# A change to a kernel

A Trainium2 kernel in raw Bass. Each change is traced through the code before it is run; then its result is given, and at the end why.

## The inputs

From the reference program:

~~~python
D_MODEL = 1024
BATCH = 1
SEQ = 512
DEPTH = 1
DEC_BATCH = 8
DEC_SEQ = 1
PAST_LEN = 1024
PAGE_SIZE = 128
MIX_WIDTH = D_MODEL
MLA_WIDTH = D_MODEL // 2
POOL_WIDTH = MIX_WIDTH - MLA_WIDTH
MLA_HEADS = 4
V_HEAD = MLA_WIDTH // MLA_HEADS
QK_NOPE = 128
QK_ROPE = 64
Q_LORA = 384
KV_LORA = 256
MLA_SCALE = (QK_NOPE + QK_ROPE) ** -0.5
Q_BLOCK = 128
POOL_WINDOWS = (2, 4, 8, 16)
POOL_GROUPS = len(POOL_WINDOWS)
POOL_GROUP_W = POOL_WIDTH // POOL_GROUPS
POOL_STATE = max(POOL_WINDOWS) - 1
N_MEM = 256
MEM_HEADS = 4
MEM_HEAD_DIM = D_MODEL // MEM_HEADS
MEM_SCALE = MEM_HEAD_DIM ** -0.5
D_FF = -(-8 * D_MODEL // (3 * 256)) * 256
IN_WIDTH = Q_LORA + KV_LORA + QK_ROPE + POOL_WIDTH
ROPE_THETA = 10000.0
EPS = 1e-6
kernel_name = "hymba_mla_pool_memxattn_step"
~~~

The reference program's inputs, by name, type and shape:

~~~text
x_prompt: float32 [1, 512, 1024]
x_sample: float32 [8, 1, 1024]
mem_prompt: float32 [1, 256, 1024]
cache_kv_latent: float32 [1, 80, 128, 256]
cache_k_rope: float32 [1, 80, 128, 64]
cache_pool: float32 [1, 8, 15, 512]
cache_mem_k: float32 [1, 8, 256, 4, 256]
cache_mem_v: float32 [1, 8, 256, 4, 256]
page_table: int32 [8, 8]
norm_mix: float32 [1, 1024]
w_in: float32 [1, 1024, 1216]
q_norm: float32 [1, 384]
w_uq: float32 [1, 384, 768]
kv_norm: float32 [1, 256]
w_uk: float32 [1, 256, 4, 128]
w_uv: float32 [1, 256, 4, 128]
w_pool: float32 [1, 4, 128, 128]
pool_scale: float32 [1, 512]
w_out: float32 [1, 1024, 1024]
norm_x: float32 [1, 1024]
mem_norm: float32 [1, 1024]
w_xq: float32 [1, 1024, 1024]
w_mk: float32 [1, 1024, 1024]
w_mv: float32 [1, 1024, 1024]
w_xo: float32 [1, 1024, 1024]
norm_ffn: float32 [1, 1024]
w_gate: float32 [1, 1024, 2816]
w_up: float32 [1, 1024, 2816]
w_down: float32 [1, 2816, 1024]
norm_final: float32 [1024]
~~~

## The kernel

This version passes the check below. Parts that the changes do not touch are left out, as marked.

~~~python
from contextlib import ExitStack
import numpy as np
import concourse.bass as bass
from concourse import mybir
F32 = mybir.dt.float32
F32R = mybir.dt.float32r
I32 = mybir.dt.int32
U32 = mybir.dt.uint32
ALU = mybir.AluOpType
ACT = mybir.ActivationFunctionType
AX = mybir.AxisListType.X
P = 128
D = 1024
KD = D // P
TP = 512
NB = 8
T = TP + NB
TH = T // 2
HALF = [(0, TH), (TH, T)]
PROMPT = [(0, TH), (TH, TP)]
NH = 4
QL, KVL, RP, PW = 384, 256, 64, 512
# ... lines 23 to 25 left out
PAGE, NPG = 128, 8
NPHYS = 80
TPP = PAGE * NPG // P
# ... lines 29 to 33 left out
NST = 15
EPS = 1e-6
MLA_SCALE = float(QH) ** -0.5
MEM_SCALE = float(MD) ** -0.5
BIG = -3.0e38
G_MIX, G_X, G_FFN, G_FIN, G_MEM, G_PS, G_Q, G_KV = 0, 8, 16, 24, 32, 40, 44, 47
NG = 49
NC_CONST = 3 * P + 2 * T + 4 * 16 + 1 + NB
SQ = 32
RAW, SPL = 2, 3
RING = 7
IN_TILES = [("ckv", 0), ("ckv", 1), ("krx",), ("cq", 0), ("cq", 1), ("cq", 2), ("up", 3), ("up", 2), ("up", 1), ("up", 0)]
S_IN = 0
# ... lines 47 to 50 left out
S_UVS = S_UV + 1
S_OUT = S_UVS + 1
# ... lines 53 to 62 left out
        self.at = {k: n for n, k in enumerate(keys)}
        assert len(self.at) == len(keys)
    def __getitem__(self, key):
        return self.at[key]
# ... lines 67 to 77 stand in the diff
            o += [("ssq", "nkv", f) for f in (0, 1)]
        if m == 7:
            o += [("ssq", "nq")]
# ... lines 81 to 115 left out
    for j in range(NF):
        o += [("g", j, 0), ("g", j, 1), ("u", j, 0), ("u", j, 1)]
        if j == 0:
            o += [("ssq", "nf", f) for f in (0, 1)]
    for m in range(KD):
        o += [("d", m, f) for f in (0, 1)]
        if m == 5:
            o += [("y", t, 0) for t in range(5)]
# ... lines 124 to 133 stand in the diff
    o += [("ms", "nkv", f) for f in (0, 1)] + [("c", r, f) for f in (0, 1) for r in (0, 1)]
    o += [("up", g, f) for g in (3, 2, 1) for f in (0, 1)]
    o += [("ms", "nq"), ("rq",), ("pm", 3)]
# ... lines 137 to 161 left out
        o += [("xo3", m, f) for f in (0, 1)]
        if m in (5, 6):
            o += [("y", t, m - 5) for t in range(5)]
# ... lines 165 to 171 stand in the diff
    o += [("c", r, f) for f in (0, 1) for r in (0, 1)]
    o += [("pm", 3), ("pm", 2)]
    for h in range(NH):
# ... lines 175 to 203 left out
ROOTS = ["n1", "nkv", "nq", "mem", "nx", "nf", "nz"]
def in_value(m, f):
    return IN_TILES[m] + (f,)
# ... lines 207 to 213 stand in the diff
    "y": lambda t, k: ("y", t, k),
}
def build(nc, a, consts, outs):
    (y_p, y_s, o_kvp, o_krp, o_poolp, o_mk, o_mv, o_kvs, o_krs, o_pools) = outs
    BANK, VAL, SPLIT = Order(bank_order()), Order(val_order()), Order(split_order())
    ctx = ExitStack()
    with ctx:
        base = -(-nc.sbuf_base // 64) * 64
        RB = T * 4
# ... lines 223 to 228 left out
        def at(name, shape, dt, offset):
            return nc.alloc_sbuf_tensor_at(name, [P] + shape, dt, offset=offset)
        def keep(name, shape, dt=F32):
            return at(name, shape, dt, take(4 * int(np.prod(shape))))
        xT = keep("xT", [KD, T])
# ... lines 234 to 236 left out
        ident = keep("ident", [P])
        perm = keep("perm", [P])
        mask = keep("mask", [P])
# ... lines 240 to 243 left out
        ones = keep("ones", [P])
        fold = keep("fold", [SQ])
        gT = keep("gT", [64])
        o_rstd = where["at"]
        rstd = keep("rstd", [T])
        rstd_kv = keep("rstd_kv", [T])
        acc = keep("acc", [T])
        sq = keep("sq", [TH])
        o_tmp = where["at"]
        tmp = keep("tmp", [4, TH])
        rq = keep("rq", [4 + NB])
        q_scale = keep("q_scale", [4])
# ... lines 256 to 265 stand in the diff
        row_ids = keep("row_ids", [NB], U32)
        own_c = keep("own_c", [2, NB, NH])
        srow = keep("srow", [16])
        b0 = take(16 * RB)
        B_hi = at("B_hi", [KD, T], F32R, b0)
        B_lo = at("B_lo", [KD, T], F32R, b0 + KD * RB)
        a0 = take(16 * RB)
# ... lines 273 to 287 left out
        wukT = keep("wukT", [NH, KVL])
# ... lines 289 to 295 left out
        x_nat = at("x_nat", [5, D], F32, o_ring)
# ... lines 297 to 309 left out
        krx = at("krx", [T], F32, o_ol + 3 * RB)
        kn_hi = at("kn_hi", [NH, TP], F32R, b0)
        kn_lo = at("kn_lo", [NH, TP], F32R, b0 + 8192)
        qr = at("qr", [NH, T], F32R, b0 + 16384)
        o_b3 = b0 + 16384 + 4 * RB
        pm_hi = [A_hi[:, 4 + g, :] for g in range(4)]
# ... lines 316 to 321 stand in the diff
        smp_nat = at("smp_nat", [KVL + RP], F32, o_b3 + 5120)
        NK = (KVL + RP) // SQ
        G16 = (P // SQ) * NH
# ... lines 325 to 328 left out
        cp_T = at("cp_T", [4, NB * NST], F32, o_pool)
        copies = at("copies", [P // SQ, P // SQ, SQ], F32, o_pool + TPP * RP * 4)
# ... lines 331 to 339 left out
        S = at("S", [TPP, SQ], F32, o_s)
# ... lines 341 to 390 left out
        y_first = at("y_first", [1], F32, o_tmp + 128)
        squared = at("squared", [4, 512], F32, b0 + 6 * D * 4)
        ps = ctx.enter_context(nc.psum_tensor("ps", [P, 8, 512], F32))
        accO = ps[:, RING]
        accS = ps[:, RING, KVL:KVL + TPP * SQ]
        def sem(name):
            return ctx.enter_context(nc.semaphore(name))
# ... lines 398 to 401 left out
        down_used = sem("down_used")
        val = sem("val")
        hi, lo = sem("hi"), sem("lo")
# ... lines 405 to 412 stand in the diff
        c_in = [sem(f"c_in{b}") for b in range(NB)]
        own_set = sem("own_set")
        fold_set = sem("fold_set")
# ... lines 416 to 420 left out
        mask_made = sem("mask_made")
        qrs_set = sem("qrs_set")
        copies_made = sem("copies_made")
# ... lines 424 to 437 left out
        kv_st = sem("kv_st")
        y_st = sem("y_st")
        g_row_in = sem("g_row_in")
# ... lines 441 to 446 stand in the diff
            n = BANK[key]
            eng.wait_ge(bank_full[n % RING], n // RING + 1)
            return ps[:, n % RING]
# ... lines 450 to 460 stand in the diff
            elif key[0] == "sc":
                eng.wait_ge(part_set, key[1] + 1)
            else:
                eng.wait_ge(bank_free[BANK[key] % RING], free_count[key])
        def frees(ins, key):
            assert key in free_count
            ins.then_inc(bank_free[BANK[key] % RING], 1)
        w_in, w_uq, w_uv = a["w_in"][0], a["w_uq"][0], a["w_uv"][0]
        def columns(w, c0, k0=0, k1=KD, n=P):
# ... lines 470 to 474 left out
        for c0 in in_cols:
# ... lines 476 to 501 left out
        def used(eng, s):
            if s >= S_DOWN:
# ... lines 504 to 506 left out
                else:
                    eng.wait_ge(down_used, 2 * m + part + 1)
# ... lines 509 to 527 left out
        def w(s, k, c0=0, n=P):
            o = k * slots[s][1] + c0
            return whi[:, s % SPL, o:o + n], wlo[:, s % SPL, o:o + n]
# ... lines 531 to 536 left out
        def store_y(eng, t):
            n = rows_of(t)
            dst = y_p[0, t * P:(t + 1) * P, :] if t < 4 else y_s.rearrange("b t d -> (b t) d")
            eng.dma_start(dst, x_rows[0:n, t, :]).then_inc(y_st, 16)
        block = ctx.enter_context(nc.Block())
        @block.sync
        def _(sp):
            def load_w(s):
                if s >= RAW:
                    sp.wait_ge(w_lo, 2 * (s - RAW + 1))
                k, n, parts = slots[s]
# ... lines 548 to 570 stand in the diff
            for i in range(NPG):
                rows = slice(i * P // NPG, (i + 1) * P // NPG)
# ... lines 573 to 579 stand in the diff
                sp.dma_start(m_nat[:, t, :], a["mem_prompt"][0, t * P:(t + 1) * P, :]).then_inc(mem_in, 16)
            for s in range(S_OUT + 3, S_XO + 2):
                load_w(s)
            full(sp, ("xq", KD - 1, 1))
            for n in range(2 * NB):
                if K3 <= n < NB + K3:
                    freed(sp, ("qb", n - K3, 1))
                elif n >= K3:
                    sp.wait_ge(v_used, n - K3 - NB + 1)
                src = a["cache_mem_k" if n < NB else "cache_mem_v"][0, n % NB]
                sp.dma_start(kv_ring[:, n % K3, :, :], src.rearrange("(p m) h d -> p m (h d)", m=2)).then_inc(kv_in[n % K3], 16)
            for s in range(S_XO + 2, NSLOT):
                load_w(s)
                if s == S_DOWN + 6:
                    full(sp, ("u", NF - 1, 1))
                    sp.dma_start(g_row[:, :], a["norm_final"].rearrange("(o d) -> o d", o=1).to_broadcast([P, D])).then_inc(g_row_in, 16)
            for t in range(0, 5, 2):
                sp.wait_ge(val, VAL["yout", t] + 1)
                store_y(sp, t)
            sp.wait_ge(stored, 16 * 7)
            sp.wait_ge(kv_st, 32)
            sp.wait_ge(y_st, 80)
        @block.gpsimd
        def _(gp):
            steps, done = [0], [0]
            def step(ins):
                steps[0] += 1
                ins.then_inc(gp_step, 1)
                gp.wait_ge(gp_step, steps[0])
# ... lines 609 to 621 stand in the diff
                        x = at_(c)[:, c0:c1]
                        if c == 0:
                            step(gp.tensor_tensor(acc[:, c0:c1], x, x, ALU.mult))
                        else:
                            step(gp.tensor_tensor(sq[:, :], x, x, ALU.mult))
                            ins = gp.tensor_tensor(acc[:, c0:c1], acc[:, c0:c1], sq[:, :], ALU.add)
                            if c == chunks - 1:
                                ins.then_inc(sums, 1)
                                done[0] += 1
# ... lines 631 to 638 stand in the diff
            gp.memset(kl[0:RP, 1, :].bitcast(F32), 0.0).then_inc(pads_set, 1)
            gp.wait_ge(pads_set, 3)
            gp.memset(q_diag[:, :], 0.0).then_inc(q_zero, 1)
            gp.wait_ge(q_zero, 1)
            gp.memset(place[:, :], 0.0).then_inc(q_zero, 1)
            gp.wait_ge(q_zero, 2)
            squares("nkv", "ckv", 2, lambda c: cT[:, c, :])
            squares("nq", "cq", 3, lambda c: cq[:, c, :])
            gp.wait_ge(ids_in, 16 * NPG)
            gp.wait_ge(rope_in, 16 * 3)
            gp.tensor_scalar(row_ids[:, :], page_ids[:, :], float(PAGE // TPP), row_in_page[:, 0:1],
                             ALU.mult, ALU.add).then_inc(rows_known, 1)
            gp.wait_ge(rows_known, 1)
            for n, g in enumerate((3, 2, 1, 0)):
                gp.wait_ge(val, VAL["up", g, 1] + 1)
                if n:
                    gp.wait_ge(val, VAL["pm", g + 1] + 1)
                src = up[:, g, :]
                width = NST + T
                for lvl in range(g + 1):
# ... lines 659 to 661 left out
                    if lvl == g:
                        ins.then_inc(winsum, 1)
                        gp.wait_ge(winsum, n + 1)
                    else:
                        step(ins)
                    src = dst
            c_rows = a["cache_kv_latent"][0].rearrange("n (p j) r -> (n p) (j r)", j=TPP)
            r_rows = a["cache_k_rope"][0].rearrange("n (p j) r -> (n p) (j r)", j=TPP)
            for b in range(NB):
                if b == 0:
                    full(gp, ("qd",))
                    gp.wait_ge(own_set, 2)
                    gp.wait_ge(val, VAL["sprod",] + 1)
                elif b == 2:
                    gp.wait_ge(lo, SPLIT["qr", 1, 1] + 1)
                elif b == 3:
                    gp.wait_ge(stored, 16 * 7)
                elif b == 5:
                    gp.wait_ge(pv_done, NH)
# ... lines 681 to 685 left out
            gp.memset(P_pad[:, :], 0.0).then_inc(pad_set, 1)
# ... lines 687 to 689 left out
            gp.memset(Pv_pad[:, :], 0.0).then_inc(vpad_set, 1)
            squares("nf", "xo2", KD, lambda c: xT[:, c, :])
        @block.scalar
        def _(act):
            splits = [0]
            def split_w(s):
                if s >= NSLOT:
                    return
                act.wait_ge(w_loaded[s % RAW], landed[s])
                if s >= SPL:
                    used(act, s - SPL)
                for c0, c1 in pieces(s):
                    act.activation(whi[:, s % SPL, c0:c1], wraw[:, s % RAW, c0:c1], ACT.Copy).then_inc(w_hi, 1)
            def high(key, dst, src, scale=1.0):
                assert SPLIT[key] == splits[0], key
                splits[0] += 1
                act.activation(dst, src, ACT.Copy, scale=scale).then_inc(hi, 1)
            def after(key):
                act.wait_ge(val, VAL[key] + 1)
            def stage(key, dst, src):
                frees(act.activation(dst, src, ACT.Copy), key)
# ... lines 711 to 733 stand in the diff
                    high(("cq", m, f), cqg_hi[:, m, c0:c1], cq[:, m, c0:c1], gain(G_Q + m))
            def pooled(g):
                after(("pm", g))
# ... lines 737 to 744 stand in the diff
                    for f, (c0, c1) in enumerate(PROMPT):
                        after(("kr", f))
                        high(("kr", f), kk[:, c0:c1], kr[:, c0:c1])
# ... lines 748 to 794 left out
            act.dma_start(o_kvs[0].rearrange("b t r -> (b t) r"), smp_nat[0:NB, 0:KVL]).then_inc(stored, 16)
            act.dma_start(o_krs[0].rearrange("b t r -> (b t) r"), smp_nat[0:NB, KVL:KVL + RP]).then_inc(stored, 16)
            freed(act, ("us",))
            act.dma_start(o_pools[0, :, NST - 1, :], us_nat[0:NB, :]).then_inc(stored, 16)
            freed(act, ("ut",))
            act.dma_start(o_poolp[0, 0], ut_nat[0:NST, :]).then_inc(stored, 16)
# ... lines 801 to 804 left out
            def exps(n):
# ... lines 806 to 808 left out
                frees(act.activation(prob[i][:, :], b[:, 0:(i + 1) * P], ACT.Exp, bias=stat[:, 1, i:i + 1],
                                     scale=q_scale[:, i:i + 1], accum_out=stat[:, 2, i:i + 1]), ("s", h, i))
            def normalise(n):
                h, i = us[n]
                if i >= 2:
                    after(("rs", h, i))
                    act.activation(prob[i][:, :], prob[i][:, :], ACT.Copy, scale=stat[:, 3, i:i + 1]).then_inc(prob_scaled, 1)
# ... lines 816 to 840 left out
            for b in range(NB):
# ... lines 842 to 844 left out
                act.activation(S_part[b % 2][:, :], x[:, 0:TPP * SQ], ACT.Copy).then_inc(part_set, 1)
            after(("bias",))
            act.activation(S[:, :, :].rearrange("p j t -> p (j t)"), accS, ACT.Exp, bias=srow[:, 5:6], scale=MLA_SCALE,
                           accum_out=srow[:, 6:7]).then_inc(s_exp, 1)
            act.activation(srow[0:SQ, 8:9], srow[0:SQ, 7:8], ACT.Exp, bias=srow[0:SQ, 5:6], scale=MLA_SCALE).then_inc(s_exp, 1)
            high(("ot",), ols_hi[:, :, :, :], full(act, ("ot",))[:, 0:2 * SQ].rearrange("p (r b h) -> p r h b", r=2, b=NB))
            high(("uvs",), A_hi[:, 0:NH, TP:T], full(act, ("uvs",))[:, 0:NH * NB].rearrange("p (h b) -> p h b", h=NH))
            for m in range(KD):
                split_w(S_OUT + m + 2)
                if m == 1:
                    act.wait_ge(mem_in, 32)
                    for t in (0, 1):
                        act.activation(m_sq[:, t, :], m_nat[:, t, :], ACT.Square, accum_out=mem_ss[:, t:t + 1]).then_inc(mem_sq, 1)
# ... lines 858 to 879 left out
            for j in range(16):
                split_w(S_MK + j + 2)
                if 4 <= j < 12:
                    act.wait_ge(lo, SPLIT["mm", j - 4] + 1)
# ... lines 884 to 897 left out
            def cexps(h):
                after(("cnegm", h))
                for ip in (0, 1):
                    b = full(act, ("cs", h, ip))
                    for i in (0, 1):
                        c = 2 * ip + i
                        ins = act.activation(Pc[:, h % 2, ip, i, :], b[:, i * NMEM:(i + 1) * NMEM], ACT.Exp,
                                             bias=cstat[:, 1, h % 2, c:c + 1], scale=MEM_SCALE,
                                             accum_out=cstat[:, 2, h % 2, c:c + 1])
# ... lines 907 to 917 left out
            act.activation(Pcs[:, :, :, :], Dc[:, :, :, :], ACT.Exp, scale=MEM_SCALE).then_inc(c_exp, 1)
            act.wait_ge(v_used, NB)
            act.activation(co_nat[:, :], accO[:, 0:MD], ACT.Copy).then_inc(co_set, 1)
# ... lines 921 to 937 left out
            def row_squares(t, k, x):
# ... lines 939 to 941 left out
                act.activation(squared[0:n, made % 4, 0:x.shape[1]], x[0:n], ACT.Square, accum_out=y_ss[0:n, t, k:k + 1]).then_inc(y_sq, 1)
            for m in range(KD):
                for part in range(3):
                    split_w(S_DOWN + 3 * m + part + 2)
                if m == 4:
                    act.activation(y_first[0:1, :], ones[0:1, 0:1], ACT.Sqrt).then_inc(root_ready, 1)
# ... lines 948 to 955 left out
            act.activation(y_rstd[:, :], y_rstd[:, :], ACT.Sqrt).then_inc(root, 1)
            after(("yinv",))
            for t in (1, 3):
                act.activation(x_rows[:, t, :], x_rows[:, t, :], ACT.Copy, scale=y_rstd[:, t:t + 1]).then_inc(y_act, 1)
# ... lines 960 to 963 left out
        def _(dve):
            steps, splits, vals = [0], [0], [0]
            def step(ins):
                steps[0] += 1
                ins.then_inc(dve_step, 1)
                dve.wait_ge(dve_step, steps[0])
            def value(key, ins):
                assert VAL[key] == vals[0], key
                vals[0] += 1
                ins.then_inc(val, 1)
            def own(key):
                dve.wait_ge(val, VAL[key] + 1)
            def settle():
                dve.wait_ge(val, vals[0])
                if splits[0]:
                    dve.wait_ge(lo, splits[0])
            def rest(dst, src, high, g=None):
                if g is None:
                    return dve.tensor_tensor(dst, src, high.bitcast(F32), ALU.subtract)
                return dve.scalar_tensor_tensor(dst, src, g, high.bitcast(F32), ALU.mult, ALU.subtract)
            def low(key, dst, src, high, g=None):
                assert SPLIT[key] == splits[0], key
                splits[0] += 1
                dve.wait_ge(hi, SPLIT[key] + 1)
                rest(dst, src, high, g).then_inc(lo, 1)
            def split_w(s):
                if s >= NSLOT:
                    return
                for i, (c0, c1) in enumerate(pieces(s)):
                    dve.wait_ge(w_hi, 2 * s + i + 1)
                    rest(wlo[:, s % SPL, c0:c1], wraw[:, s % RAW, c0:c1], whi[:, s % SPL, c0:c1]).then_inc(w_lo, 1)
            def inverse_rms(norm, width, dst):
                for f, (c0, c1) in enumerate(HALF):
                    b = full(dve, ("ssq", norm, f))
                    value(("ms", norm, f), dve.tensor_scalar(dst[:, c0:c1], b[:, 0:TH], 1.0 / width, EPS, ALU.mult, ALU.add))
                dve.wait_ge(root, ROOTS.index(norm) + 1)
                step(dve.reciprocal(dst[:, :], dst[:, :]))
            def add_residual(key, out_key, m, f):
# ... lines 1002 to 1005 left out
                value(out_key, ins)
            def scaled(key, dst, r, f, out_key):
                c0, c1 = HALF[f]
                b = full(dve, key)
                settle()
# ... lines 1011 to 1038 stand in the diff
                settle()
                dve.tensor_tensor(tmp[:, 0, :], x[:, c0:c1], rope_c[:, c0:c1], ALU.mult)
                frees(dve.tensor_tensor(tmp[:, 1, :], b[:, 0:TH], rope_s[:, c0:c1], ALU.mult), rot_key)
                freed(dve, rot_key)
                value(out_key, dve.tensor_tensor(dst[:, c0:c1], tmp[:, 0, :], tmp[:, 1, :], ALU.add))
            def evicted(m):
                key = IN_TILES[m]
                for f, (c0, c1) in enumerate(HALF):
                    if key[0] == "cq":
                        dst = cq[:, key[1], c0:c1]
                    elif key[0] == "ckv":
                        dst = cT[:, key[1], c0:c1]
                    elif key[0] == "krx":
                        dst = krx[:, c0:c1]
# ... lines 1053 to 1058 stand in the diff
            def pooled(g, n):
                win = WINDOWS[g]
                x, ws = up[:, g, NST:NST + T], ws1[:, NST:NST + T]
# ... lines 1062 to 1068 left out
                old = cp_T[:, g, :].rearrange("p (b t) -> p b t", b=NB)[:, :, NST - win + 1:NST]
                step(dve.tensor_reduce(ps_[:, 0, :], old, AX, ALU.add))
                step(dve.tensor_tensor(ps_[:, 0, :], ps_[:, 0, :], x[:, TP:T], ALU.add))
                value(("pm", g), dve.scalar_tensor_tensor(pm[:, TP:T], ps_[:, 0, :], 1.0 / win, x[:, TP:T], ALU.mult, ALU.subtract))
# ... lines 1073 to 1080 stand in the diff
                    gained(1)
                    dve.wait_ge(rope_in, 48)
                    for f, (c0, c1) in enumerate(PROMPT):
                        rope(krx, kr, ("rotk", f), f, ("kr", f))
                    dve.wait_ge(pads_set, 3)
                    for f, (c0, c1) in enumerate(PROMPT):
                        dve.wait_ge(hi, SPLIT["kr", f] + 1)
# ... lines 1088 to 1104 left out
                if m == 8:
                    value(("ms", "nq"), dve.tensor_scalar(rq[:, :], full(dve, ("ssq", "nq"))[:, 0:4 + NB], 1.0 / QL, EPS, ALU.mult, ALU.add))
                    dve.wait_ge(root, ROOTS.index("nq") + 1)
# ... lines 1108 to 1112 left out
            for h in range(NH):
                if h % 2 == 0:
                    split_w(S_UQ + h // 2 + 2)
                for f, (c0, c1) in enumerate(PROMPT):
                    b = full(dve, ("un", h, f))
                    if f:
                        dve.wait_ge(hi, SPLIT["un", h, f] + 1)
# ... lines 1120 to 1128 left out
            for g in (0, 1):
# ... lines 1130 to 1133 left out
                for h in (0, 1):
                    dve.tensor_tensor(qrs[0:RP, :, 2 * g + h], qx[RP * h:RP * h + RP, g, TP:T], rq[RP * h:RP * h + RP, 4:4 + NB],
                                      ALU.mult).then_inc(qrs_set, 1)
                for f, (c0, c1) in enumerate(PROMPT):
                    dve.wait_ge(hi, SPLIT["qr", g, f] + 1)
# ... lines 1139 to 1260 left out
            for m in range(KD):
# ... lines 1262 to 1266 left out
                if m == 1:
                    dve.wait_ge(mem_sq, 2)
                    value(("ms", "mem"), dve.tensor_scalar(mem_ss[:, 2:4], mem_ss[:, 0:2], 1.0 / D, EPS, ALU.mult, ALU.add))
                    dve.wait_ge(root, ROOTS.index("mem") + 1)
# ... lines 1271 to 1273 left out
                    for k in range(4):
                        b = full(dve, ("mt", k))
                        dve.wait_ge(hi, SPLIT["mt", k] + 1)
# ... lines 1277 to 1290 left out
            for m in range(KD):
# ... lines 1292 to 1297 left out
                dve.tensor_copy(qcs[:, m, :], tmp[:, 2 * (m % 2) + 1, TH - NB:TH]).then_inc(qcs_set, 1)
# ... lines 1299 to 1392 left out
            value(("ms", "nz"), dve.tensor_scalar(y_rstd[:, :], y_rstd[:, :], 1.0 / D, EPS, ALU.mult, ALU.add))
# ... lines 1394 to 1398 left out
            dve.wait_ge(root, ROOTS.index("nz") + 1)
# ... lines 1400 to 1406 left out
        def _(pe):
            uses, order = [0], bank_order()
            def out(key):
                n = BANK[key]
                assert n == uses[0], key
                uses[0] += 1
                if n >= RING:
                    freed(pe, order[n - RING])
                return ps[:, n % RING]
            def filled(ins, key):
                ins.then_inc(bank_full[BANK[key] % RING], 1)
            def after(key):
                pe.wait_ge(val, VAL[key] + 1)
            def split(key):
                pe.wait_ge(lo, SPLIT[key] + 1)
            def weights(s):
                pe.wait_ge(w_lo, 2 * (s + 1))
            def mm3(dst, left, right, first, last):
                pe.matmul(dst, left[0], right[0], start=first, stop=False)
                pe.matmul(dst, left[0], right[1], start=False, stop=False)
                return pe.matmul(dst, left[1], right[0], start=False, stop=last)
            def tile(key, s, rights, c0=0, n=TH, chunks=None):
                b = out(key)
                for k, right in enumerate(rights):
                    ins = mm3(b[:, 0:n], w(s, k, c0), right, k == 0, k == len(rights) - 1)
                filled(ins, key)
                return ins
            def sum_squares(norm, order):
                for f, (c0, c1) in enumerate(HALF):
# ... lines 1436 to 1483 stand in the diff
            for p, (s, key) in enumerate(((S_UQ, "un"), (S_UQ + 1, "un"), (S_UQ + 2, "ur"))):
                weights(s)
                for i in (0, 1):
                    for f, (c0, c1) in enumerate(HALF):
# ... lines 1488 to 1549 left out
            pe.wait_ge(copies_made, 1)
# ... lines 1551 to 1580 left out
            pe.wait_ge(mask_made, 2)
# ... lines 1582 to 1695 left out
            for m in range(KD):
                weights(S_XQ + m)
                for f, (c0, c1) in enumerate(HALF):
                    if m == 0:
# ... lines 1700 to 1706 stand in the diff
                for c in range(4):
                    ins = pe.transpose(b[0:NB, c * P:(c + 1) * P], qcs[:, 4 * k + c, :], ident[:, :])
                filled(ins, ("qt", k))
# ... lines 1710 to 1768 left out
            for j in range(NF):
                for i, key in enumerate(("g", "u")):
                    s = S_FFN + 2 * j + i
                    weights(s)
                    for f, (c0, c1) in enumerate(HALF):
                        if j == 0 and i == 0:
# ... lines 1775 to 1781 stand in the diff
                for i, m in enumerate(chunks):
                    ins = pe.transpose(b[0:n, i * P:(i + 1) * P], xT[:, m, c:c + n], ident[:, :])
# ... lines 1784 to 1822 left out
def constants():
    f = np.float32
    perm = np.zeros((P, P), f)
# ... lines 1826 to 1828 left out
    mask = np.where(k <= q, f(0), f(BIG))
# ... lines 1830 to 1838 left out
    row = (np.arange(P) % (PAGE // TPP)).astype(f)[:, None]
# ... lines 1840 to 1842 left out
def kernel(**inputs):
# ... lines 1844 to 1853 left out
    consts = nc.dram_tensor("in_consts_dram", table.shape, F32, kind="ExternalInput").ap()
# ... lines 1855 to 1858 left out
~~~

## The check

Each version is built for the chip and then run in the instruction-level simulator with its race detector on. The run must end, and the outputs must be finite and agree with the reference within bounds. A version can fail by a data race, a semaphore race, a deadlock, NaN or inf, wrong values, a read of memory that it has not written, or a refusal by the build. The simulator fills memory that was never written with NaN and refuses most reads of bytes that still belong to an earlier tile.

## Change 1, to the kernel above

~~~diff
--- before.py
+++ after.py
@@ -67,11 +67,12 @@
 def units():
     return [(h, i) for h in range(NH) for i in range(4)]
 def bank_order():
-    o = [("gain",), ("xs",)] + [("xt", c) for c in range(KD)] + [("cp",)] + [("wuk", h) for h in range(NH)]
-    for m in range(10):
+    o = [("gain",), ("xs",)] + [("xt", c) for c in range(5)]
+    o += [("in", 0, f) for f in (0, 1)] + [("xt", 6), ("xt", 7), ("bc",)] + [("in", 1, f) for f in (0, 1)]
+    for m in range(2, 10):
         o += [("in", m, f) for f in (0, 1)]
-        if m == 1:
-            o += [("ssq", "n1", f) for f in (0, 1)]
+        if m == 2:
+            o += [("cp",)] + [("wuk", h) for h in range(NH)]
         if m == 3:
             o += [("rotk", f) for f in (0, 1)]
         if m == 4:
@@ -124,10 +125,10 @@
     o += [("y", t, 1) for t in range(5)] + [("z", 0), ("z", 1)]
     return o
 def val_order():
-    o = [("gT",), ("xs1",)] + [("x1", c) for c in range(KD)] + [("cpT",)]
-    o += [("ms", "n1", f) for f in (0, 1)]
+    o = [("gT",), ("xsg",), ("xs1",)] + [("x1", c) for c in range(0, KD, 2)]
+    o += [("ms", "n1"), ("n1d",), ("bc",)]
     o += [("ckv", r, f) for r in (0, 1) for f in (0, 1)]
-    o += [("krx", f) for f in (0, 1)]
+    o += [("krx", f) for f in (0, 1)] + [("cpT",)]
     o += [("cq", m, f) for m in (0, 1) for f in (0, 1)]
     o += [("kr", f) for f in (0, 1)]
     o += [("cq", 2, f) for f in (0, 1)]
@@ -165,7 +166,7 @@
     o += [("ms", "nz"), ("z", 0), ("z", 1), ("yinv",)] + [("yout", t) for t in (0, 2, 4)]
     return o
 def split_order():
-    o = [("x1", c) for c in range(KD)] + [("xs1",)]
+    o = [("xs1",)] + [("x1", c) for c in range(KD)]
     o += [("cq", m, f) for m in (0, 1) for f in (0, 1)]
     o += [("kr", f) for f in (0, 1)]
     o += [("cq", 2, f) for f in (0, 1)]
@@ -207,7 +208,7 @@
 BY_LOW = ("ot", "un", "py", "kn", "v", "pt", "uvs", "mt", "cpt", "cpv", "cot")
 BY_VALUE = {
     "ssq": lambda norm, *f: ("ms", norm) + f,
-    "gain": lambda: ("gT",), "xs": lambda: ("xs1",), "xt": lambda c: ("x1", c), "cp": lambda: ("cpT",),
+    "gain": lambda: ("gT",), "xs": lambda: ("xs1",), "bc": lambda: ("bc",), "cp": lambda: ("cpT",),
     "in": in_value, "qls": lambda: ("qls",),
     "o": lambda m, f: ("xo1", m, f), "xq": lambda m, f: ("xq", m, f), "xo": lambda m, f: ("xo2", m, f),
     "g": lambda j, f: ("gv", j, f), "d": lambda m, f: ("xo3", m, f),
@@ -256,10 +257,14 @@
         ident_r = at("ident_r", [P], F32R, o_tmp + 2560)
         mask_r = at("mask_r", [P], F32R, o_tmp + 3072)
         qls = keep("qls", [2, NB, NH])
+        n1_diag = at("n1_diag", [4, P], F32, o_tmp)
+        n1_diag_s = at("n1_diag_s", [NB], F32, o_tmp + 2048)
         stat = keep("stat", [4, 4])
         cstat = keep("cstat", [4, 2, 4])
         mem_ss = keep("mem_ss", [4])
         cols = keep("cols", [8, NB, NH])
+        xsg = cols[:, 0:2].rearrange("p a b h -> p (a b h)").rearrange("p (c n) -> p c n", c=KD)
+        n1 = cols[:, 7].rearrange("p b h -> p (b h)")[:, 0:5]
         diag = keep("diag", [NB * NH])
         ps_ = keep("ps_", [4, NB])
         page_ids = keep("page_ids", [NB], I32)
@@ -316,6 +321,8 @@
         pm_lo = [A_lo[:, 4 + g, :] for g in range(4)]
         wuk_raw = at("wuk_raw", [2, NH * NOPE], F32, a0)
         gains = at("gains", [P], F32, a0 + 4096)
+        x_sq = at("x_sq", [4, D], F32, a0 + KD * RB)
+        x_sq2 = at("x_sq2", [D], F32, a0 + 4 * RB)
         cp_nat = at("cp_nat", [PW], F32, a0 + 4096 + 512)
         c_nat = at("c_nat", [4, KVL], F32, o_b3)
         kr_nat = at("kr_nat", [4, RP], F32, o_b3 + 4096)
@@ -405,8 +412,10 @@
         root = sem("root")
         sums = sem("sums")
         dve_step, act_step, gp_step = sem("dve_step"), sem("act_step"), sem("gp_step")
-        consts_in, gains_in, x_in, wuk_in, cp_in, rope_in, ids_in, mem_in = (
-            sem(n) for n in ("consts_in", "gains_in", "x_in", "wuk_in", "cp_in", "rope_in", "ids_in", "mem_in"))
+        ident_in, xs_in, x_squared, n1_set = sem("ident_in"), sem("xs_in"), sem("x_squared"), sem("n1_set")
+        x_in = [sem(f"x_in{t}") for t in range(4)]
+        consts_in, gains_in, wuk_in, cp_in, rope_in, ids_in, mem_in = (
+            sem(n) for n in ("consts_in", "gains_in", "wuk_in", "cp_in", "rope_in", "ids_in", "mem_in"))
         ones_set, pads_set = sem("ones_set"), sem("pads_set")
         winsum = sem("winsum")
         rows_known = sem("rows_known")
@@ -441,6 +450,7 @@
         y_sq = sem("y_sq")
         y_act = sem("y_act")
         root_ready = sem("root_ready")
+        xt5_full = sem("xt5_full")
         def gain(row):
             return gT[:, row:row + 1]
         def full(eng, key):
@@ -450,11 +460,18 @@
         own_frees = [0] * RING
         free_count = {}
         for n, key in enumerate(bank_order()):
-            if key[0] not in BY_LOW and key[0] not in BY_VALUE and key[0] != "sc":
+            if key[0] not in BY_LOW and key[0] not in BY_VALUE and key[0] not in ("sc", "xt"):
                 own_frees[n % RING] += 1
                 free_count[key] = own_frees[n % RING]
+        def copied(eng, c):
+            if c % 2:
+                eng.wait_ge(hi, SPLIT["x1", c] + 1)
+            else:
+                eng.wait_ge(val, VAL["x1", c] + 1)
         def freed(eng, key):
-            if key[0] in BY_LOW:
+            if key[0] == "xt":
+                copied(eng, key[1])
+            elif key[0] in BY_LOW:
                 eng.wait_ge(lo, SPLIT[key] + 1)
             elif key[0] in BY_VALUE:
                 eng.wait_ge(val, VAL[BY_VALUE[key[0]](*key[1:])] + 1)
@@ -548,23 +565,20 @@
                 view = wraw[:, s % RAW, 0:k * n].rearrange("p (k n) -> p k n", k=k)
                 for c0, width, src in parts:
                     sp.dma_start(view[:, :, c0:c0 + width], src).then_inc(w_loaded[s % RAW], 16)
-            c = 0
-            for t, n in ((ident, P), (perm, P), (mask, P)):
+            sp.dma_start(ident[:, :], consts[:, 0:P]).then_inc(ident_in, 16)
+            sp.dma_start(x_nat[0:NB, 4, :], a["x_sample"].rearrange("b t d -> (b t) d")).then_inc(xs_in, 16)
+            for t in range(4):
+                sp.dma_start(x_nat[:, t, :], a["x_prompt"][0, t * P:(t + 1) * P, :]).then_inc(x_in[t], 16)
+            load_w(0)
+            load_w(1)
+            c = P
+            for t, n in ((perm, P), (mask, P)):
                 sp.dma_start(t[:, :], consts[:, c:c + n]).then_inc(consts_in, 16)
                 c += n
-            row = 0
-            for name, n in (("norm_mix", 8), ("norm_x", 8), ("norm_ffn", 8), ("norm_final", 8), ("mem_norm", 8),
-                            ("pool_scale", 4), ("q_norm", 3), ("kv_norm", 2)):
-                g = a[name] if name == "norm_final" else a[name][0]
-                sp.dma_start(gains[row:row + n, :], g.rearrange("(c p) -> c p", p=P)).then_inc(gains_in, 16)
-                row += n
-            sp.dma_start(x_nat[0:NB, 4, :], a["x_sample"].rearrange("b t d -> (b t) d")).then_inc(x_in, 16)
-            for t in range(4):
-                sp.dma_start(x_nat[:, t, :], a["x_prompt"][0, t * P:(t + 1) * P, :]).then_inc(x_in, 16)
-            load_w(0)
-            load_w(1)
             sp.dma_start(wuk_raw[:, :, :], a["w_uk"][0].rearrange("(k p) h n -> p k (h n)", p=P)).then_inc(wuk_in, 16)
             sp.dma_start(cp_nat[0:NB * NST, :], a["cache_pool"][0].rearrange("b t c -> (b t) c")).then_inc(cp_in, 16)
+            load_w(2)
+            load_w(3)
             sp.dma_start(rope_c[:, :], consts[:, c:c + T]).then_inc(rope_in, 16)
             sp.dma_start(rope_s[:, :], consts[:, c + T:c + 2 * T]).then_inc(rope_in, 16)
             sp.dma_start(small[:, :], consts[:, c + 2 * T:]).then_inc(rope_in, 16)
@@ -573,7 +587,7 @@
                 sp.dma_start(page_ids[rows, :], a["page_table"][:, i:i + 1].rearrange("b o -> o b")
                              .to_broadcast([P // NPG, NB]), allow_slow_non_contiguous=True).then_inc(ids_in, 16)
             sp.dma_start(o_pools[0, :, 0:NST - 1, :], a["cache_pool"][0, :, 1:NST, :]).then_inc(stored, 16)
-            for s in range(2, S_OUT + 3):
+            for s in range(4, S_OUT + 3):
                 load_w(s)
             sp.wait_ge(lo, SPLIT["uvs",] + 1)
             for t in range(2):
@@ -609,13 +623,10 @@
             gp.memset(ones[:, :], 1.0).then_inc(ones_set, 1)
             gp.wait_ge(ones_set, 1)
             def squares(norm, src, chunks, at_):
-                prev = {"n1": None, "nkv": "n1", "nq": "nkv", "nx": "nq", "nf": "nx"}[norm]
+                prev = {"nkv": None, "nq": "nkv", "nx": "nq", "nf": "nx"}[norm]
                 for c in range(chunks):
                     for f in (0, 1):
-                        if norm == "n1":
-                            gp.wait_ge(val, VAL["x1", c] + 1 if f == 0 else VAL["xs1",] + 1)
-                        else:
-                            gp.wait_ge(val, VAL[src, c, f] + 1)
+                        gp.wait_ge(val, VAL[src, c, f] + 1)
                         if c == 0 and prev:
                             full(gp, ("ssq", prev) if prev == "nq" else ("ssq", prev, f))
                         c0, c1 = HALF[f]
@@ -631,8 +642,8 @@
                                 gp.wait_ge(sums, done[0])
                             else:
                                 step(ins)
-            squares("n1", "x1", KD, lambda c: xT[:, c, :])
             full(gp, ("in", 0, 0))
+            gp.wait_ge(x_squared, 5)
             gp.memset(up[:, :, 0:NST], 0.0).then_inc(pads_set, 1)
             gp.wait_ge(pads_set, 1)
             gp.memset(kl[RP:P, 0, :].bitcast(F32), 0.0).then_inc(pads_set, 1)
@@ -711,23 +722,49 @@
             def roots(norm, t):
                 after(("ms", norm) if norm in ("mem", "nq") else ("ms", norm, 1))
                 act.activation(t, t, ACT.Sqrt).then_inc(root, 1)
-            split_w(0)
-            after(("gT",))
+            row = 0
+            for name, n in (("norm_mix", 8), ("norm_x", 8), ("norm_ffn", 8), ("norm_final", 8), ("mem_norm", 8),
+                            ("pool_scale", 4), ("q_norm", 3), ("kv_norm", 2)):
+                g = a[name] if name == "norm_final" else a[name][0]
+                act.dma_start(gains[row:row + n, :], g.rearrange("(c p) -> c p", p=P)).then_inc(gains_in, 16)
+                row += n
+            def row_square(t):
+                act.wait_ge(x_in[t], 16)
+                act.activation(x_sq[:, min(t, 2), :], x_nat[:, t, :], ACT.Square, accum_out=n1[:, t:t + 1]).then_inc(x_squared, 1)
+            act.wait_ge(n1_set, 1)
+            act.activation(y_first[0:1, :], n1[0:1, 0:1], ACT.Sqrt).then_inc(root_ready, 1)
+            row_square(0)
+            row_square(1)
+            after(("xsg",))
+            high(("xs1",), B_hi[:, :, TP:T], xsg)
             for c in range(KD):
-                after(("x1", c))
-                high(("x1", c), B_hi[:, c, 0:TP], xT[:, c, 0:TP], gain(G_MIX + c))
-            after(("xs1",))
-            for c in range(KD - 1):
-                act.activation(B_hi[:, c, TP:T], xT[:, c, TP:T], ACT.Copy, scale=gain(G_MIX + c))
-            high(("xs1",), B_hi[:, KD - 1, TP:T], xT[:, KD - 1, TP:T], gain(G_MIX + KD - 1))
-            split_w(1)
-            for h in range(NH):
-                frees(act.activation(wukT[:, h, :], full(act, ("wuk", h))[:, 0:KVL], ACT.Copy), ("wuk", h))
-            act.wait_ge(consts_in, 48)
-            act.activation(copies[:, :, :, :], ident[:, :].rearrange("p (k x) -> p k x", x=SQ).unsqueeze(2)
-                           .to_broadcast([P, P // SQ, P // SQ, SQ]), ACT.Copy).then_inc(copies_made, 1)
-            act.activation(ident_r[:, :], ident[:, :], ACT.Copy).then_inc(mask_made, 1)
-            act.activation(mask_r[:, :], mask[:, :], ACT.Copy, scale=1e-8).then_inc(mask_made, 1)
+                if c % 2:
+                    b = accO if c == 5 else full(act, ("xt", c))
+                    if c == 5:
+                        act.wait_ge(xt5_full, 1)
+                    act.activation(xT[:, c, 0:TP], b, ACT.Copy)
+                    high(("x1", c), B_hi[:, c, 0:TP], b, gain(G_MIX + c))
+                else:
+                    after(("x1", c))
+                    high(("x1", c), B_hi[:, c, 0:TP], xT[:, c, 0:TP], gain(G_MIX + c))
+                if c == 1:
+                    split_w(0)
+                if c == 3:
+                    split_w(1)
+                if c == 5:
+                    row_square(3)
+                    act.wait_ge(xs_in, 16)
+                    act.activation(x_sq[0:NB, 3, :], x_nat[0:NB, 4, :], ACT.Square, accum_out=n1[0:NB, 4:5]).then_inc(x_squared, 1)
+            after(("ms", "n1"))
+            act.activation(n1, n1, ACT.Sqrt).then_inc(root, 1)
+            def turned_weights():
+                for h in range(NH):
+                    frees(act.activation(wukT[:, h, :], full(act, ("wuk", h))[:, 0:KVL], ACT.Copy), ("wuk", h))
+                act.wait_ge(consts_in, 32)
+                act.activation(copies[:, :, :, :], ident[:, :].rearrange("p (k x) -> p k x", x=SQ).unsqueeze(2)
+                               .to_broadcast([P, P // SQ, P // SQ, SQ]), ACT.Copy).then_inc(copies_made, 1)
+                act.activation(ident_r[:, :], ident[:, :], ACT.Copy).then_inc(mask_made, 1)
+                act.activation(mask_r[:, :], mask[:, :], ACT.Copy, scale=1e-8).then_inc(mask_made, 1)
             def gained(m):
                 for f, (c0, c1) in enumerate(HALF):
                     after(("cq", m, f))
@@ -737,8 +774,8 @@
                 high(("pm", g), pm_hi[g], pm[:, :])
             for m in range(10):
                 split_w(S_IN + m + 2)
-                if m == 1:
-                    roots("n1", rstd[:, :])
+                if m == 2:
+                    turned_weights()
                 if m in (3, 4):
                     gained(m - 3)
                 if m == 4:
@@ -1011,28 +1048,42 @@
                 ins = dve.tensor_tensor(dst, b[:, 0:TH], r[:, c0:c1], ALU.mult)
                 value(out_key, ins)
             step(dve.memset(qrs[:, :, :], 0.0))
-            dve.wait_ge(consts_in, 48)
+            dve.memset(n1, 1.0).then_inc(n1_set, 1)
+            dve.wait_ge(ident_in, 16)
             dve.tensor_reduce(fold[:, :], ident[:, :].rearrange("p (g x) -> p x g", x=SQ), AX, ALU.add).then_inc(fold_set, 1)
-            ins = dve.tensor_copy(gT[:, 0:NG], full(dve, ("gain",))[:, 0:NG])
-            value(("gT",), ins)
+            value(("gT",), dve.tensor_copy(gT[:, 0:NG], full(dve, ("gain",))[:, 0:NG]))
+            b = full(dve, ("xs",))[:, 0:KD * NB].rearrange("p (c n) -> p c n", c=KD)
             own(("gT",))
-            b = full(dve, ("xs",))
-            ins = dve.tensor_copy(xT[:, :, TP:T], b[:, 0:KD * NB].rearrange("p (c n) -> p c n", c=KD))
-            value(("xs1",), ins)
-            for c in range(KD):
-                ins = dve.tensor_copy(xT[:, c, 0:TP], full(dve, ("xt", c)))
-                value(("x1", c), ins)
-                if c:
-                    low(("x1", c - 1), B_lo[:, c - 1, 0:TP], xT[:, c - 1, 0:TP], B_hi[:, c - 1, 0:TP], gain(G_MIX + c - 1))
-            low(("x1", KD - 1), B_lo[:, KD - 1, 0:TP], xT[:, KD - 1, 0:TP], B_hi[:, KD - 1, 0:TP], gain(G_MIX + KD - 1))
-            dve.wait_ge(hi, SPLIT["xs1",] + 1)
-            for c in range(KD - 1):
-                rest(B_lo[:, c, TP:T], xT[:, c, TP:T], B_hi[:, c, TP:T], gain(G_MIX + c))
-            low(("xs1",), B_lo[:, KD - 1, TP:T], xT[:, KD - 1, TP:T], B_hi[:, KD - 1, TP:T], gain(G_MIX + KD - 1))
+            value(("xsg",), dve.tensor_tensor(xsg, b, gT[:, G_MIX:G_MIX + KD].unsqueeze(2).to_broadcast([P, KD, NB]), ALU.mult))
+            value(("xs1",), dve.tensor_copy(xT[:, :, TP:T], b))
+            low(("xs1",), B_lo[:, :, TP:T], xsg, B_hi[:, :, TP:T])
+            dve.wait_ge(n1_set, 1)
+            dve.wait_ge(x_in[2], 16)
+            dve.tensor_tensor_reduce(x_sq2[:, :], x_nat[:, 2, :], x_nat[:, 2, :], 1.0, 0.0, ALU.mult, ALU.add,
+                                     n1[:, 2:3]).then_inc(x_squared, 1)
+            def copy_x(c):
+                value(("x1", c), dve.tensor_copy(xT[:, c, 0:TP], full(dve, ("xt", c))))
+            def low_x(c):
+                low(("x1", c), B_lo[:, c, 0:TP], xT[:, c, 0:TP], B_hi[:, c, 0:TP], gain(G_MIX + c))
+            copy_x(0)
+            copy_x(2)
+            low_x(0)
+            low_x(1)
             split_w(0)
+            copy_x(4)
+            low_x(2)
+            low_x(3)
             split_w(1)
-            ins = dve.tensor_copy(cp_T[:, :, :], full(dve, ("cp",))[:, 0:4 * NB * NST].rearrange("p (g n) -> p g n", g=4))
-            value(("cpT",), ins)
+            copy_x(6)
+            for c in range(4, KD):
+                low_x(c)
+            dve.wait_ge(x_squared, 5)
+            value(("ms", "n1"), dve.tensor_scalar(n1, n1, 1.0 / D, EPS, ALU.mult, ALU.add))
+            dve.wait_ge(root, ROOTS.index("n1") + 1)
+            step(dve.reciprocal(n1, n1))
+            for t in range(4):
+                dve.tensor_scalar(n1_diag[:, t, :], ident[:, :], n1[:, t:t + 1], None, ALU.mult)
+            value(("n1d",), dve.tensor_scalar(n1_diag_s[0:NB, :], ident[0:NB, 0:NB], n1[0:NB, 4:5], None, ALU.mult))
             def rope(x, dst, rot_key, f, out_key):
                 c0, c1 = HALF[f]
                 b = full(dve, rot_key)
@@ -1053,6 +1104,9 @@
                     else:
                         dst = up[:, key[1], NST + c0:NST + c1]
                     scaled(("in", m, f), dst, rstd, f, in_value(m, f))
+                if m == 2:
+                    b = full(dve, ("cp",))[:, 0:4 * NB * NST]
+                    value(("cpT",), dve.tensor_copy(cp_T[:, :, :], b.rearrange("p (g n) -> p g n", g=4)))
             def gained(m):
                 for f, (c0, c1) in enumerate(HALF):
                     low(("cq", m, f), cqg_lo[:, m, c0:c1], cq[:, m, c0:c1], cqg_hi[:, m, c0:c1], gain(G_Q + m))
@@ -1073,8 +1127,10 @@
                 low(("pm", g), pm_lo[g], pm[:, :], pm_hi[g])
             for m in range(10):
                 split_w(S_IN + m + 2)
-                if m == 1:
-                    inverse_rms("n1", D, rstd)
+                if m == 0:
+                    b = full(dve, ("bc",))
+                    dve.tensor_copy(rstd[:, 0:TP], b)
+                    value(("bc",), dve.tensor_copy(rstd[:, TP:T], accO[:, 0:NB]))
                     evicted(0)
                 if m == 4:
                     evicted(4)
@@ -1436,48 +1492,86 @@
                     pe.wait_ge(sums, 2 * order + f + 1)
                     key = ("ssq", norm, f)
                     filled(pe.matmul(out(key)[:, 0:TH], ones[:, :], acc[:, c0:c1], start=True, stop=True), key)
-            pe.wait_ge(consts_in, 48)
-            pe.wait_ge(gains_in, 16 * 8)
-            filled(pe.transpose(out(("gain",))[:, 0:NG], gains[0:NG, :], ident[0:NG, 0:NG]), ("gain",))
-            pe.wait_ge(x_in, 16 * 5)
-            b = out(("xs",))
-            for c in range(KD):
-                ins = pe.transpose(b[:, c * NB:(c + 1) * NB], x_nat[0:NB, 4, c * P:(c + 1) * P], ident[0:NB, 0:NB])
-            filled(ins, ("xs",))
-            for c in range(KD):
-                b = out(("xt", c))
+            pe.wait_ge(ident_in, 16)
+            b_gain, b_xs = out(("gain",)), out(("xs",))
+            xt = [out(("xt", c)) for c in range(5)] + [accO]
+            def turn_x(t, c):
+                return pe.transpose(xt[c][:, t * P:(t + 1) * P], x_nat[:, t, c * P:(c + 1) * P], ident[:, :])
+            for t in range(4):
+                pe.wait_ge(x_in[t], 16)
+                for c in range(6):
+                    ins = turn_x(t, c)
+                    if t == 3 and c < 5:
+                        filled(ins, ("xt", c))
+                    elif t == 3:
+                        ins.then_inc(xt5_full, 1)
+                if t == 0:
+                    pe.wait_ge(gains_in, 16 * 8)
+                    filled(pe.transpose(b_gain[:, 0:NG], gains[0:NG, :], ident[0:NG, 0:NG]), ("gain",))
+                    pe.wait_ge(xs_in, 16)
+                    for c in range(KD):
+                        ins = pe.transpose(b_xs[:, c * NB:(c + 1) * NB], x_nat[0:NB, 4, c * P:(c + 1) * P], ident[0:NB, 0:NB])
+                    filled(ins, ("xs",))
+            def turn_chunk(c):
+                xt.append(out(("xt", c)))
                 for t in range(4):
-                    ins = pe.transpose(b[:, t * P:(t + 1) * P], x_nat[:, t, c * P:(c + 1) * P], ident[:, :])
+                    ins = turn_x(t, c)
                 filled(ins, ("xt", c))
-            pe.wait_ge(cp_in, 16)
-            b = out(("cp",))
-            n = NB * NST
-            for g in range(4):
-                ins = pe.transpose(b[:, g * n:(g + 1) * n], cp_nat[0:n, g * P:(g + 1) * P], ident[0:n, 0:n])
-            filled(ins, ("cp",))
-            pe.wait_ge(wuk_in, 16)
-            for h in range(NH):
-                b = out(("wuk", h))
-                for k in (0, 1):
-                    ins = pe.transpose(b[:, k * P:(k + 1) * P], wuk_raw[:, k, h * P:(h + 1) * P], ident[:, :])
-                filled(ins, ("wuk", h))
+            def in_chunk(m, k):
+                split(("x1", k))
+                for f, (c0, c1) in enumerate(HALF):
+                    ins = mm3(in_bank[m][f][:, 0:TH], w(S_IN + m, k), (B_hi[:, k, c0:c1], B_lo[:, k, c0:c1]), k == 0, k == KD - 1)
+                    if k == KD - 1:
+                        filled(ins, ("in", m, f))
+            in_bank = [[out(("in", 0, f)) for f in (0, 1)]]
+            split(("xs1",))
+            weights(S_IN)
+            in_chunk(0, 0)
+            turn_chunk(6)
+            in_chunk(0, 1)
+            turn_chunk(7)
+            b_bc = out(("bc",))
+            in_bank.append([out(("in", 1, f)) for f in (0, 1)])
+            in_chunk(0, 2)
+            in_chunk(0, 3)
+            weights(S_IN + 1)
+            for k in range(KD):
+                in_chunk(1, k)
+                if k < 4:
+                    in_chunk(0, k + 4)
             pe.wait_ge(ones_set, 1)
-            split(("xs1",))
-            for m in range(10):
+            after(("n1d",))
+            pe.wait_ge(hi, SPLIT["x1", 5] + 1)
+            for t in range(4):
+                pe.matmul(b_bc[:, t * P:(t + 1) * P], ones[:, :], n1_diag[:, t, :], start=True, stop=True)
+            filled(pe.matmul(accO[:, 0:NB], ones[0:NB, :], n1_diag_s[0:NB, :], start=True, stop=True), ("bc",))
+            pe.wait_ge(consts_in, 32)
+            for m in range(2, 10):
                 weights(S_IN + m)
                 for f, (c0, c1) in enumerate(HALF):
                     ins = tile(("in", m, f), S_IN + m, [(B_hi[:, k, c0:c1], B_lo[:, k, c0:c1]) for k in range(KD)])
-                if m == 1:
-                    sum_squares("n1", 0)
+                if m == 2:
+                    pe.wait_ge(cp_in, 16)
+                    b = out(("cp",))
+                    n = NB * NST
+                    for g in range(4):
+                        ins = pe.transpose(b[:, g * n:(g + 1) * n], cp_nat[0:n, g * P:(g + 1) * P], ident[0:n, 0:n])
+                    filled(ins, ("cp",))
+                    pe.wait_ge(wuk_in, 16)
+                    for h in range(NH):
+                        b = out(("wuk", h))
+                        for k in (0, 1):
+                            ins = pe.transpose(b[:, k * P:(k + 1) * P], wuk_raw[:, k, h * P:(h + 1) * P], ident[:, :])
+                        filled(ins, ("wuk", h))
                 if m == 3:
                     for f, (c0, c1) in enumerate(HALF):
                         after(("krx", f))
                         filled(pe.matmul(out(("rotk", f))[:, 0:TH], perm[:, :], krx[:, c0:c1], start=True, stop=True), ("rotk", f))
                 if m == 4:
-                    sum_squares("nkv", 1)
+                    sum_squares("nkv", 0)
                 if m == 7:
                     b = out(("ssq", "nq"))
-                    pe.wait_ge(sums, 2 * 2 + 2)
+                    pe.wait_ge(sums, 2 * 1 + 2)
                     for t in range(4):
                         pe.matmul(b[:, t:t + 1], acc[:, t * P:(t + 1) * P], ones[:, 0:1], start=True, stop=True)
                     filled(pe.matmul(b[:, 4:4 + NB], ones[:, :], acc[:, TP:T], start=True, stop=True), ("ssq", "nq"))
@@ -1700,7 +1794,7 @@
                         split(("xo1", KD - 1, f))
                     ins = tile(("xq", m, f), S_XQ + m, B(c0, c1))
                 if m == 0:
-                    sum_squares("nx", 3)
+                    sum_squares("nx", 2)
             pe.wait_ge(qcs_set, KD)
             for k in (0, 1):
                 b = out(("qt", k))
@@ -1775,7 +1869,7 @@
                             split(("xo2", KD - 1, f))
                         ins = tile((key, j, f), s, B(c0, c1))
                 if j == 0:
-                    sum_squares("nf", 4)
+                    sum_squares("nf", 3)
             def turn_rows(key, t, chunks):
                 n, c = rows_of(t), t * P
                 b = out(key)
~~~

### Trace

1. Hunks in order.
 - `bank_order`: `xt` 5 leaves the ring, `in` 0 and 1 are opened early, `bc` is added, and `cp`/`wuk` move behind `in` 2.
 - `val_order`, `split_order`: `xsg`, `n1d`, `bc` are new, only even `x1` remain values, and `xs1` is split 0.
 - `BY_VALUE`: `xt` leaves, `bc` enters.
 - New aliases: `n1_diag` and `n1_diag_s` in tmp, `xsg` and `n1` in `cols`, `x_sq` and `x_sq2` in the A region.
 - Semaphores `ident_in`, `xs_in`, `x_in[t]`, `x_squared`, `n1_set`, `xt5_full`.
 - `free_count`/`freed` treat `xt` by `copied`.
 - Sync: loads reordered, and gains move to ScalarE's queue.
 - GpSimd: `squares("n1")` goes and a wait on `x_squared` comes.
 - ScalarE, VectorE, TensorE: new opening. The `sum_squares` orders drop by one.

2. Ring numbers. n = 0 gain, 1 xs, 2..6 xt0..4, 7 and 8 `in` 0, 9 xt6, 10 xt7, 11 bc, 12 and 13 `in` 1, 14 and 15 `in` 2, 16 cp, 17..20 wuk, 21 `in` 3. TensorE calls `out` as gain, xs, xt0..4, `in` 0, xt6, xt7, `b_bc`, `in` 1, `in` 2, cp, wuk. The assert `n == uses[0]` holds. Fills per bank keep the same order: bank 0 gain, in(0,0), in(2,0); bank 4 xt2, bc; bank 5 xt3, in(1,0). `n // RING + 1` therefore names the right fill.

3. Value and split counts. VectorE issues gT 0, xsg 1, xs1 2, x1 0/2/4/6 as 3..6, ms 7, n1d 8, bc 9, then ckv. That equals `val_order`; `cpT` follows `krx` at the end of `evicted(2)`. Highs run xs1, then c = 0..7; lows run xs1, 0, 1, 2, 3, 4..7. Both match. The line that evicts chunk 1 is left out.

4. Is there a wait cycle at the start?
 - TensorE needs `gT` for n=7, `xs1` for n=8, and `weights(S_IN)` with `w_lo` >= 2. VectorE reaches `split_w(0)` after `low_x(1)`, which needs `hi` >= 3. ScalarE supplies it at c=1 from the filled xt1, then runs its own `split_w(0)`.
 - n=9 needs x1 0, n=10 hi of chunk 1, n=11 x1 2, n=12 hi of chunk 3, n=13 x1 4. `copy_x(4)` stands behind `split_w(0)` only.
 - `copy_x(6)` needs xt6, turned after `in_chunk(0, 0)`, whose inputs are already met.
 - ScalarE c=7 needs xt7, turned after `in_chunk(0, 1)`. `split_w(1)` on ScalarE is at c=3, before c=4, and VectorE meets it after `low_x(3)`.
 No cycle appears.

5. The later part. `n1d` needs `ms`, `root` >= 1 and `x_squared` 5; none waits on `bc`. VectorE's m=0 `split_w(2)` needs ScalarE's m=0 split after the Sqrt, and slot 2, which sync loads once `w_lo` >= 2. `load_w(3)` needs `w_lo` >= 4, reached without rope data. wuk3 (n=20) needs in(1,1) evicted, which precedes VectorE's m=2 turn; `turned_weights` then proceeds. in(3,0) needs krx from `evicted(2)`. This closes too.

6. `x_squared` increments: ScalarE t=0, 1, 3 and the sample, VectorE t=2, five in all. Both waits ask for 5, so no subset meets them. `x_in[t]` has one DMA each, so 16 means landed, as the Trainium skill's DMA page requires. `gains_in` and `consts_in` are waited at their totals, 128 and 32.

7. Bank 7 (`accO`) carries xt5. ScalarE reads it after `xt5_full`, which is incremented by the t=3 transpose. TensorE rewrites `accO[:, 0:NB]` only after `hi` of chunk 5. VectorE reads it after `full(bc)`, incremented by that very matmul. The PSUM page asks for guarding by bank, and here each handover is guarded. A later writer passes n=14, which waits for ckv, after bc.

8. Accumulation. `in` 0 and `in` 1 interleave over four different banks, each with start at k=0 only. xt6 and xt7 occupy banks 2 and 3, `in` 0 banks 0 and 1, `in` 1 banks 5 and 6, bc bank 4. Open groups share no bank, so no start flag clears another's bits. The bc matmuls never accumulate.

9. Are the aliases disjoint? RB is 2080.
 - `x_sq` is a0+16640..33024, inside 33280. `x_sq2` is a0+8320..12416, beyond `cp_nat`, which ends at 6656. The four `x_sq` rows are 0, 1, 2 (t=3) and 3.
 - `n1_diag` is tmp 0..2048, `n1_diag_s` 2048..2080, `ident_r` from 2560.
 - `y_first` at +128 overlaps `n1_diag`. ScalarE writes it before the Sqrt that raises `root`, and VectorE writes the diagonal after that wait.
 - `xsg` takes 64 floats of `cols`, `n1` five of the last 32.

10. Who writes each new read first? `n1` is memset to 1.0 in every partition, so partitions 8..127 of column 4 are finite. ScalarE waits `n1_set`. ScalarE's use of `gT` follows `after(("xsg",))`, value 2, beyond gT. `xT` of odd chunks is copied before the `high` whose increment VectorE awaits; ScalarE's queue is strict FIFO by the Trainium skill's architecture pages. ScalarE's `ident` read follows VectorE values that stand behind `ident_in`. `perm` is used after `consts_in` 32.

11. Removed orders. GpSimd's memsets of `up`, `kl`, `q_diag`, `place` once followed cp and wuk through `full(in 0 0)`; now these transposes come later. Could one overlay a0..a0+6656? Those addresses are in left-out lines, so this stays an unseen point. For `x_nat`, `full(in 0 0)` covers all transposes and `x_squared` 5 covers the square readers.

12. Values and sums. bc gives 1/rms of token j in column t*P+j on every partition, matching the former ones-matmul. The bias EPS and 1/D are kept. `sums` is asked at 2 for nkv f=1, 4 for nq, then orders 2 and 3; GpSimd now makes exactly those.

13. Operands. `tensor_tensor_reduce` has two SBUF inputs at partition 0 and an fp32 [P,1] accumulator output; the `xsg` product has one PSUM input. `root_ready` gains an early increment, and any waiter is in left-out lines.

14. Forecast: no printed line leads to a fault. The riskiest new access is the reuse of `accO` for the rstd row, closed by `pe.wait_ge(hi, SPLIT["x1", 5] + 1)`. The remaining doubt is the hidden addresses behind GpSimd's earlier memsets.

Verdict before the run: it passes the check (chance of passing: 76 in 100).

### Result

The version failed with a data race.

~~~text
RaceCondition: Single-core race (core 0)
WRITE(cols_75) without proper synchronization with prior op READ(cols_75) which is Activation instruction #9, but this WRITE is only synchronized with Activation instructions through #0.
Prior Instruction I-840 : ACT Activation wait:S[n1_set]>=1 out=[dt.float32@y_first_199_set:[[1, 1], [1, 1]]] in=[dt.float32@cols_75_set+224:[[256, 1], [1, 1]], 0, 1, 0] func=ActivationFunctionType.Sqrt  update:S[root_ready]++1
Current Instruction I-842 : ACT Activation wait:S[x_in0]>=16 out=[dt.float32@x_sq_126_set:[[4096, 128], [1, 1024]], dt.float32@cols_75_set+224:[[256, 128], [1, 1]]] in=[dt.float32@x_nat_105_set:[[5120, 128], [1, 1024]], 0, 1, 0] func=ActivationFunctionType.Square  update:S[x_squared]++1
~~~

## Trying a fix

The message names two ScalarE instructions. I-840, Activation #9 after eight gain DMAs and a wait, is the change's early Sqrt: it reads one element of `cols_75` at +224, which is `n1[0:1, 0:1]` (7 * 32 floats). I-842 is `row_square(0)`, whose `accum_out` writes `n1[:, 0:1]`. Between them stands only the wait on `x_in0`, so nothing shows the read finished; the write is synchronized with Activation only through #0. Queue order, which step 10 rests on, starts instructions in turn but does not supply that completion. The repair tried here makes ScalarE wait for its Sqrt. Its increment moves to `n1_set`, awaited at 2. That also removes the added early `root_ready` increment. The other `accum_out` writes take separate columns.

~~~diff
--- before.py
+++ after.py
@@ -733,5 +733,6 @@
                 act.activation(x_sq[:, min(t, 2), :], x_nat[:, t, :], ACT.Square, accum_out=n1[:, t:t + 1]).then_inc(x_squared, 1)
             act.wait_ge(n1_set, 1)
-            act.activation(y_first[0:1, :], n1[0:1, 0:1], ACT.Sqrt).then_inc(root_ready, 1)
+            act.activation(y_first[0:1, :], n1[0:1, 0:1], ACT.Sqrt).then_inc(n1_set, 1)
+            act.wait_ge(n1_set, 2)
             row_square(0)
             row_square(1)
~~~

ScalarE now proceeds to `row_square(0)` only when the Sqrt has completed, so the read of `n1` is over before its column is written. VectorE's `n1_set` wait at 1 stays sound: the second increment follows ScalarE's wait for the memset's increment, and VectorE writes only column 2. No cycle arises, and `root_ready` keeps its old count. The main risk is a second hidden fault, above all an overlap with addresses in left-out lines. Chance of passing: 70 in 100.

The patched version passed the check.

The run confirms that waiting for the Sqrt through `n1_set` cures the fault; the patched version was not run on a chip. It gives up only the early `root_ready` increment; that its removal was needed is proven by no run. "VectorE writes only column 2" is false: `dve.tensor_scalar(n1, n1, ...)` later writes all five, after `x_squared` 5.

## Why change 1 failed

The deciding rule comes from the message: a write after a read of the same bytes on ScalarE needs a wait or an explicit drain that shows the read to be complete, since the checker does not take queue order as completion; the wait on `x_in0` that stood between says nothing of the Sqrt. Before the change no such pair stood here: `n1` did not exist, and the printed warm-up Sqrt read the constant `ones[0:1, 0:1]`.

Harm on a chip is unclear (not run). A late read would alter only `y_first`; no printed line reads it.

The trace in hindsight. Step 10 passed over the pair. It noted "ScalarE waits `n1_set`", which orders both instructions after VectorE's memset, and never asked what orders them against each other. It also closed the odd `xT` chunks with "ScalarE's queue is strict FIFO", an argument that the checker refuses between ScalarE's own accesses; that closure is sound because VectorE waits for `hi` of a later ScalarE instruction. Step 9 looked at `y_first` over `n1_diag`, the Sqrt's output, but not at its input. Step 13 rightly saw that `root_ready` "gains an early increment", but did not ask whether ScalarE waits for it before `row_square(0)`; it does not.

Step 14's "no printed line leads to a fault" was therefore false: the Sqrt reads `n1[0:1, 0:1]`, and the next call makes `accum_out=n1[:, t:t + 1]` the same column.

To carry over. When a warm-up or dummy instruction is added, check its input as well as its output against the next writes on the same engine: under this checker a read followed by a write of the same bytes on ScalarE needs an explicit drain, or a semaphore wait that shows the read to be complete, directly or through another engine; queue order, or a wait for something else, is not accepted.
